# A change to a kernel

A Trainium2 kernel in Tile for eight cores. Each change is traced through the code before it is run; then its result is given, and at the end why.

## The inputs

From the reference program:

~~~python
D_MODEL = 1024
BATCH = 1
SEQ = 1024
DEPTH = 2
GRID_W = 64
CTX_LEN = 256
EPS = 1e-6
ROPE_BASE = 10000.0
CONV_CH = 256
CONV_K = 31
RET_HEADS = 4
RET_DK = 64
RET_DV = 64
RET_CHUNK = 64
MLA_HEADS = 8
MLA_Q_RANK = 256
MLA_KV_RANK = 128
MLA_NOPE = 64
MLA_ROPE = 32
MLA_V = 64
D_MIX = CONV_CH + RET_HEADS * RET_DV + MLA_HEADS * MLA_V
PROJ_SIZES = (2 * CONV_CH, RET_HEADS * RET_DK, RET_HEADS * RET_DK, RET_HEADS * RET_DV, RET_HEADS * RET_DV,
              MLA_Q_RANK, MLA_KV_RANK, MLA_ROPE)
D_IN = 2 * CONV_CH + 2 * RET_HEADS * RET_DK + 2 * RET_HEADS * RET_DV + MLA_Q_RANK + MLA_KV_RANK + MLA_ROPE
D_FF = ((8 * D_MODEL // 3 + 255) // 256) * 256
ATTN_BLOCK = 128
kernel_name = "hybrid_conv_retention_mla_dit_block"
_drawn_inputs = setup_float32
def setup_float32(seed: int = 0) -> dict:
    key = jax.random.key(0)
    ks = iter(jax.random.split(key, 32))
    L = DEPTH
    def nrm(shape, scale):
        return jax.random.normal(next(ks), shape, jnp.float32) * scale
    def gain(n):
        return 1.0 + nrm((L, n), 0.02)
    base = jnp.log1p(-jnp.power(2.0, -5.0 - jnp.arange(RET_HEADS, dtype=jnp.float32)))
    return {
        "x": nrm((BATCH, SEQ, D_MODEL), 1.0),
        "c": nrm((BATCH, D_MODEL), 1.0),
        "ctx": nrm((BATCH, CTX_LEN, D_MODEL), 1.0),
        "c_ctx": nrm((D_MODEL,), 1.0),
        "mod_w": nrm((L, D_MODEL, 6 * D_MODEL), 0.5 * D_MODEL ** -0.5),
        "mod_b": nrm((L, 6 * D_MODEL), 0.02),
        "pre1_g": gain(D_MODEL),
        "post1_g": gain(D_MODEL),
        "pre2_g": gain(D_MODEL),
        "post2_g": gain(D_MODEL),
        "w_in": nrm((L, D_MODEL, D_IN), D_MODEL ** -0.5),
        "conv_w": nrm((L, CONV_K, CONV_CH), CONV_K ** -0.5),
        "conv_b": nrm((L, CONV_CH), 0.02),
        "conv_ln_g": gain(CONV_CH),
        "conv_ln_b": nrm((L, CONV_CH), 0.02),
        "ret_log_decay": base[None, None, :] * jnp.exp(nrm((L, 2, RET_HEADS), 0.1)),
        "ret_gn_g": gain(RET_HEADS * RET_DV),
        "mla_q_norm_g": gain(MLA_Q_RANK),
        "mla_w_uq": nrm((L, MLA_Q_RANK, MLA_HEADS * (MLA_NOPE + MLA_ROPE)), MLA_Q_RANK ** -0.5),
        "mla_kv_norm_g": gain(MLA_KV_RANK),
        "mla_w_ukv": nrm((L, MLA_KV_RANK, MLA_HEADS * (MLA_NOPE + MLA_V)), MLA_KV_RANK ** -0.5),
        "w_out": nrm((L, D_MIX, D_MODEL), D_MIX ** -0.5),
        "ffn_w_in": nrm((L, D_MODEL, 2 * D_FF), D_MODEL ** -0.5),
        "ffn_w_out": nrm((L, D_FF, D_MODEL), D_FF ** -0.5),
    }
def setup_float32(seed=0):
    import zlib
    import numpy as np
    out = dict(_drawn_inputs(seed))
    spreads = {}
    factors = {'pre1_g': 4.381,
     'post1_g': 6.546,
     'pre2_g': 5.027,
     'post2_g': 6.865,
     'conv_b': 5.706,
     'conv_ln_g': 35.566,
     'conv_ln_b': 36.165,
     'ret_gn_g': 8.0,
     'mla_q_norm_g': 8.0,
     'mla_kv_norm_g': 8.0}
    for name, (base, spread) in spreads.items():
        noise = np.random.default_rng([zlib.crc32(name.encode()), seed]).standard_normal(out[name].shape)
        drawn = base * np.exp(spread * noise) if base else spread * noise
        out[name] = __import__('jax').numpy.asarray(drawn.astype(out[name].dtype))
    for name, factor in factors.items():
        out[name] = (out[name] * factor).astype(out[name].dtype)
    return out
def setup_inputs():
    return {k: jnp.asarray(v).astype(jnp.bfloat16) for k, v in setup_float32(0).items()}
~~~

## The kernel

This version passes the check below. Parts that the changes do not touch are left out, as marked.

~~~python
import numpy as np
import concourse.bass as bass
import concourse.tile as tile
from concourse import mybir
F32 = mybir.dt.float32
F16 = mybir.dt.float16
BF = mybir.dt.bfloat16
ALU = mybir.AluOpType
ACT = mybir.ActivationFunctionType
AX = mybir.AxisListType
PSUM = bass.MemoryType.PSUM
RG = [list(range(8))]
EIGHT = ("core_a", "core_b", "hbm")
D = 1024
NT = 160
NL = 128
FF = 2816
EPS = 1e-6
# ... lines 19 to 27 left out
def _tables():
# ... lines 29 to 32 left out
    for r in range(8):
# ... lines 34 to 45 left out
        def rope_tab(width, parts):
            f = width // 4
            inv = 10000.0 ** (-np.arange(f) / f)
# ... lines 49 to 66 left out
    ident = np.eye(128)
# ... lines 68 to 79 left out
def kernel(tc, ins, outs):
    nc = tc.nc
    V, S, G, T, Q = nc.vector, nc.scalar, nc.gpsimd, nc.tensor, nc.sync
    core_np, shared_np = _tables()
    FC = core_np.shape[2]
    core_tab = nc.inline_tensor(core_np, name="core_tab")
    shared_tab = nc.inline_tensor(shared_np, name="shared_tab")
    pid = nc.sync.partition_id()
    import contextlib
    es = contextlib.ExitStack()
# ... lines 90 to 109 stand in the diff
        c2 = cst.tile([128, 2], BF, name="c2")
# ... lines 111 to 118 stand in the diff
        xin = wk.tile([128, 1024], BF, tag="Pt", name="xin")
        Q.dma_start(xin[:], ins["x"][0])
        cin = wk.tile([32, 1024], BF, tag="Pt", name="cin")
        Q.dma_start(cin[:], ins["ctx"][0])
        sh = cst.tile([128, 384], F16, name="sh")
        S.dma_start(sh[:], shared_tab[:, :])
        ident, rot64, rot32 = sh[:, 0:128], sh[:, 128:256], sh[:, 256:384]
# ... lines 126 to 128 left out
        for n, nb in (("pre1_g", 8), ("post1_g", 8), ("pre2_g", 8), ("post2_g", 8), ("conv_b", 2), ("conv_ln_g", 2),
# ... lines 130 to 132 left out
            row += 2 * nb
        pb = cst.tile([96, 128], BF, name="pb")
        S.dma_start(pb[:], ins["mod_b"][:, :].rearrange("l (b p) -> (l b) p", p=128))
        pc = cst.tile([124, 128], BF, name="pc")
        S.dma_start(pc[:], ins["conv_w"][:, :, :].rearrange("l k (b p) -> (l k b) p", p=128))
# ... lines 138 to 145 stand in the diff
        RC, RS = ct[:, 2688:2848], ct[:, 2848:3008]
        MC, MS = ct[:, 3008:3168], ct[:, 3168:3328]
# ... lines 148 to 155 stand in the diff
            t = ps.tile([128, 1024], BF, tag="mm", name="tp")
            T.transpose(t[:, 0:n], src[0:n, :], identb[0:n, 0:n])
            o = cst.tile([128, n], F32, name=name)
            V.tensor_copy(o[:], t[:, 0:n])
# ... lines 160 to 166 left out
        MOD = cst.tile([128, 2, 48, 2], F32, name="MOD")
# ... lines 168 to 172 left out
        def gather(dst, src):
            with tc.collective(replica_groups=RG, shared_outs=[dst], sems=1) as cc:
                inc = cc.remote_dma_broadcast_einops(dst, src, remote_sem=cc.sems[0], repeat="R p f -> S p R f")
                cc.wait_inc(cc.sems[0], inc, acquire=[dst])
        mp0 = cst.tile([128, 32], F32, name="mp0")
        mg0 = cst.tile([128, 8, 32], F32, name="mg0")
        mod_part(0, 0, mp0[:])
        gather(mg0[:], mp0[:])
        xT = one.tile([128, 8, NT], F32, name="xT")
# ... lines 182 to 192 left out
        def par(n, l):
            r0, nb = off[n]
            return PT[:, r0 + l * nb:r0 + (l + 1) * nb]
        V.reduce_sum(MOD[:, 0, 0:16, :], mg0[:].rearrange("p r (b v) -> p b v r", v=2), axis=AX.X)
        V.tensor_tensor(MOD[:, 0, 0:16, :], MOD[:, 0, 0:16, :], MB[:, 0:16].unsqueeze(2).broadcast_to([128, 16, 2]), ALU.add)
        lg = cst.tile([128, 16], F32, name="lg")
        V.tensor_copy(lg[:], lgb[:])
        def scaled(n, l, f, name):
            o = cst.tile([128, off[n][1]], F32, name=name)
            V.tensor_scalar(o[:], par(n, l), f, None, ALU.mult)
# ... lines 203 to 220 stand in the diff
            Q.dma_start(wq, ins["mla_w_uq"][l].rearrange("(k p) n -> p k n", p=128))
            wkv_ = ring.tile([128, 2048], BF, tag="w", name="w")
            wkv = wkv_[:, 0:1024].rearrange("p (h e) -> p h e", h=8)
            Q.dma_start(wkv, ins["mla_w_ukv"][l].rearrange("p (h e) -> p h e", h=8))
            wq2 = wk.tile([128, 2, 768], BF, tag="wuq2", name="wuq2", bufs=1)
            wqv = wq.rearrange("p k (h e) -> p k h e", h=8)
            wk2 = wk.tile([128, 8, 64], BF, tag="wk2", name="wk2", bufs=1)
            G.tensor_copy(wk2[:], wkv[:, :, 0:64])
            for k in range(2):
                G.tensor_copy(wq2[:, k, 0:512].rearrange("p (h e) -> p h e", h=8), wqv[:, k, :, 0:64])
# ... lines 231 to 242 stand in the diff
            gather(mg1[:], mp1[:])
            V.reduce_sum(MOD[:, 0, 16:48, :], mg1[:, :, 0:64].rearrange("p r (b v) -> p b v r", v=2), axis=AX.X)
            V.reduce_sum(MOD[:, 1, :, :], mg1[:, :, 64:160].rearrange("p r (b v) -> p b v r", v=2), axis=AX.X)
            V.tensor_tensor(MOD[:, 0, 16:48, :], MOD[:, 0, 16:48, :], MB[:, 16:48].unsqueeze(2).broadcast_to([128, 32, 2]), ALU.add)
# ... lines 247 to 270 left out
        def build_diag(l):
            dg = one.tile([128, 31, 2, 128], F16, tag="dg", name="dg")
            for k in range(31):
                for b in range(2):
                    i = (l * 31 + k) * 2 + b
# ... lines 276 to 368 stand in the diff
                tr = mmt()
                trv = tr[:, 0:320].rearrange("p (b t) -> p b t", b=2)
                T.matmul(trv[:, :, 0:width], rot64, raw[:, :, 0:width], start=True, stop=True)
                a = wk.tile([128, 2, NT], F16, tag="ra", name="ra", bufs=1)
                V.tensor_tensor(a[:, :, 0:width], raw[:, :, 0:width], RC[:, 0:width].unsqueeze(1).broadcast_to([128, 2, width]), ALU.mult)
# ... lines 374 to 390 stand in the diff
                T.transpose(tt[:, 128 * b:128 * (b + 1)], vraw[:, b, 0:128], ident)
            V.tensor_copy(G2[:, 384:640], tt[:, 0:256])
            t = mmt()
# ... lines 394 to 407 left out
            else:
                G.memset(YP[:, :, 158:220], 0.0)
            G.tensor_copy(ev[:, 0, 0], YP[:, :, 15:30])
            G.tensor_copy(ev[:, 1, 0], YP[:, :, 128:143])
# ... lines 412 to 418 stand in the diff
            for b in range(2):
# ... lines 420 to 430 stand in the diff
                gemm8(tv[:, b, 0:W], win[512], 128 * b, 128, h, W)
            qT = wk.tile([128, 2, NT], F16, tag="qT", name="qT", bufs=1)
            rope64(tv[:, :, 0:W], qT[:, :, 0:W], 1.0, W)
            t = mmt()
# ... lines 435 to 461 left out
            ra = wk.tile([128, 2, NT], F16, tag="ra", name="ra", bufs=1)
            V.tensor_tensor(ra[:, :, 0:W], raw[:, :, 0:W], MC[:, 0:W].unsqueeze(1).broadcast_to([128, 2, W]), ALU.mult)
            rb = wk.tile([128, 2, NT], F16, tag="rb", name="rb", bufs=1)
# ... lines 465 to 475 stand in the diff
                GP1 = {0: coef_g(0, "post1_g", 16, "GP1_0"), 1: coef_g(1, "post1_g", 16, "GP1_1")}
# ... lines 477 to 571 stand in the diff
                V.tensor_copy(kvc[:, b], R2[:, :, 160 * b + 128:160 * b + 160])
                V.tensor_copy(kvc[:, 2 + b], R2[:, :, 320 + 32 * b:352 + 32 * b])
            kvcv = kvc[:].rearrange("p a r t -> p a (r t)")
# ... lines 575 to 580 left out
            acc = acct("ro")
            if not last:
                accc = acct("roc")
            for hd in range(4):
                p0, b = 64 * (hd % 2), hd // 2
# ... lines 586 to 588 left out
                for n in range(2):
                    t = stt_()
                    for i in range(4):
                        kb = 4 * n + i
# ... lines 593 to 607 left out
            ttv = tt[:, 0:320].rearrange("p (b t) -> p b t", b=2)
            for seg, (a, np_, c0) in enumerate(((acc, 128, 0), (None if last else accc, 32, 128))):
                if a is None:
                    continue
                av = a[0:np_, 0:256].rearrange("p (h e) -> p h e", h=4)
# ... lines 613 to 616 left out
                V.tensor_tensor(d[0:np_], av, mu[0:np_].broadcast_to([np_, 4, 64]), ALU.subtract)
                d2 = wk.tile([128, 4, 64], F32, tag="gd2", name="gd2", bufs=1)
                G.tensor_tensor(d2[0:np_], d[0:np_], d[0:np_], ALU.mult)
# ... lines 620 to 627 stand in the diff
                    T.transpose(ttv[:, b, c0:c0 + np_], yr[0:np_, 2 * b:2 * b + 2, :].rearrange("p h e -> p (h e)"), ident[0:np_, 0:np_])
            for b in range(2):
                V.scalar_tensor_tensor(mix[:, 2 + b, 0:W], ttv[:, b, 0:W], gn05[:, b:b + 1], sg[:, b, 0:W], ALU.mult, ALU.mult)
            for side in range(2):
# ... lines 632 to 636 left out
                for seg in range(1 if last else 2):
                    o0 = (0, 158)[seg] if side == 0 else (143, 205)[seg]
# ... lines 639 to 653 left out
            acc = acct()
            for b in range(2):
                T.matmul(acc[:, 0:W], onesm[:], cdh[:, b, 0:W], start=(b == 0), stop=(b == 1))
            acc2 = acct()
            for b in range(2):
# ... lines 659 to 669 stand in the diff
                th = wk.tile([128, NT], F32, tag="th2", name="th2")
                S.activation(th[:, 0:W], zt[:, 0:W], ACT.Tanh, scale=0.5, bias=lnb05[:, b:b + 1])
                V.tensor_scalar(zt[:, 0:W], zt[:, 0:W], 0.5, lnb05[:, b:b + 1], ALU.mult, ALU.add)
                V.scalar_tensor_tensor(mix[:, b, 0:W], th[:, 0:W], 1.0, zt[:, 0:W], ALU.add, ALU.mult)
            yp = wk.tile([128, 8, NT], F32, tag="yp", name="yp", bufs=1)
            acc = acct()
            for i in range(4):
                for m in range(2):
                    t = mmt()
                    gemm8(t[:, 0:W], wout[i], 128 * m, 128, mix, W)
# ... lines 680 to 686 stand in the diff
                for m in range(2):
                    t = mmt()
# ... lines 689 to 697 stand in the diff
            yp = wk.tile([128, 8, NT], F32, tag="yp", name="yp", bufs=1)
            acc = acct()
            for i in range(4):
                ws = [chunk(ins["ffn_w_out"][l, 128 * k0:128 * k1, 256 * i:256 * (i + 1)], k1 - k0, 256) for k0, k1 in ((0, 8), (8, 16), (16, 22))]
                for m in range(2):
                    t = mmt()
                    for k in range(22):
                        T.matmul(t[:, 0:W], ws[k // 8][:, k % 8, 128 * m:128 * m + 128], hid[:, k, 0:W], start=(k == 0), stop=(k == 21))
                    post(t[:, 0:W], 2 * i + m, GP2[l], yp, acc, W)
# ... lines 707 to 713 stand in the diff
        for hf in range(2):
            t = mmt()
            for i in range(4):
                T.transpose(t[:, 128 * i:128 * i + 128], xT[:, 4 * hf + i, 0:128], identf[:])
# ... lines 718 to 721 left out
~~~

## The check

Each version is built for the chip and then run in the instruction-level simulator with its race detector on. The run must end, and the outputs must be finite and agree with the reference within bounds. A version can fail by a data race, a semaphore race, a deadlock, NaN or inf, wrong values, a read of memory that it has not written, or a refusal by the build. The simulator fills memory that was never written with NaN and refuses most reads of bytes that still belong to an earlier tile. Tile gives a tile its slot at its first write; tiles of one tag take their slots in the order in which the code first writes them, while other ready work may be reordered; a deadlock over slots is found when the kernel is built.

## Change 1, to the kernel above

~~~diff
--- before.py
+++ after.py
@@ -90,20 +90,24 @@
     with es:
         P = lambda name, bufs=1, **k: es.enter_context(tc.tile_pool(name=name, bufs=bufs, **k))
         cst = P("cst")
-        ring = P("ring", 13)
+        ring = P("ring", 12)
         wk = P("wk", 2)
         one = P("one")
-        ps = P("ps", 4, space=PSUM)
+        ps = P("ps", 3, space=PSUM)
         pst = P("pst", 2, space=PSUM)
-        pacc = P("pacc", 2, space=PSUM)
+        pacc = P("pacc", 3, space=PSUM)
         def mmt(name="mm"):
             return ps.tile([128, 512], F32, tag="mm", name=name)
         def stt_(name="st"):
             return pst.tile([128, 512], F32, tag="st", name=name)
         def acct(name="acc"):
             return pacc.tile([128, 512], F32, tag="acc", name=name)
-        def chunk(src, nk, n):
+        def hold(w, gate):
+            if gate is not None:
+                G.tensor_copy(w[0:1, 0:1], gate)
+        def chunk(src, nk, n, gate=None):
             w = ring.tile([128, 2048], BF, tag="w", name="w")
+            hold(w, gate)
             wv = w[:, 0:nk * n].rearrange("p (k n) -> p k n", k=nk)
             Q.dma_start(wv, src.rearrange("(k p) n -> p k n", p=128))
             return wv
@@ -111,8 +115,9 @@
         Q.dma_start(c2[:, 0:1], ins["c"][0, :].rearrange("(p o) -> p o", o=1))
         Q.dma_start(c2[:, 1:2], ins["c_ctx"][:].rearrange("(p o) -> p o", o=1))
         mw = {}
-        def load_mod(l, g):
+        def load_mod(l, g, gate=None):
             w = ring.tile([128, 2048], BF, tag="w", name="w")
+            hold(w, gate)
             Q.dma_start(w[:], ins["mod_w"][l, :, 2048 * g:2048 * (g + 1)])
             mw[l, g] = w
         load_mod(0, 0)
@@ -138,8 +143,6 @@
         lgb = cst.tile([128, 16], BF, name="lgb")
         S.dma_start(lgb[:], ins["ret_log_decay"][:, :, :].rearrange("l d h -> (l d h)").rearrange("(o n) -> o n", o=1).broadcast_to([128, 16]))
         ct = cst.tile([128, FC], F16, name="ct")
-        Q.dma_start(ct[:], core_tab[bass.ds(pid, 1), :, :].rearrange("o p f -> (o p) f"))
-        o_ = 0
         dplus, dminus = ct[:, 0:1024], ct[:, 1024:2048]
         cf, cb = ct[:, 2048:2304], ct[:, 2304:2560]
         dcp, dcm = ct[:, 2560:2624], ct[:, 2624:2688]
@@ -148,8 +151,30 @@
         hm = ct[:, 3328:3344]
         identb = cst.tile([128, 128], BF, name="identb")
         V.tensor_copy(identb[:], ident)
-        ones = cst.tile([128, 128], BF, name="ones")
+        ones = cst.tile([128, 128], F16, name="ones")
         V.memset(ones[:], 1.0)
+        inv = {}
+        for n_ in (1024, 128, 256):
+            inv[n_] = cst.tile([128, 1], BF, name=f"inv{n_}")
+            V.memset(inv[n_][:], 1.0 / n_)
+        mhalf = cst.tile([128, 4], F32, name="mhalf")
+        V.memset(mhalf[:], -0.5)
+        PK = cst.tile([128, 1088], F16, name="PK")
+        PV = cst.tile([128, 8, 66], F16, name="PV")
+        KEc = cst.tile([128, 4, 256], F16, name="KEc")
+        KOc = cst.tile([128, 4, 256], F16, name="KOc")
+        VVc = cst.tile([128, 2, 8, 66], F16, name="VVc")
+        QE = cst.tile([128, 4, NT], F16, name="QE")
+        QO = cst.tile([128, 4, NT], F16, name="QO")
+        PKE = PK[:, 0:512].rearrange("p (j t) -> p j t", j=4)
+        PKO = PK[:, 512:1024].rearrange("p (j t) -> p j t", j=4)
+        for ke, ko in ((PKE, PKO), (KEc, KOc)):
+            G.memset(ke[96:128, :, :], 1.0)
+            G.memset(ko[0:32, :, :], 0.0)
+            G.memset(ko[0:1, :, :], 1.0)
+        G.memset(QO[0:32, :, :], 0.0)
+        G.memset(PV[:, :, 64:66], 1.0)
+        G.memset(VVc[:, :, :, 64:66], 1.0)
         onesm = cst.tile([128, 128], F16, name="onesm")
         V.memset(onesm[:], 1.0 / 256)
         def tr_params(src, n, name):
@@ -203,18 +228,24 @@
             return o
         def coef_a(l, gname, blk, name):
             o = cst.tile([128, 8, 2], F32, name=name)
-            V.tensor_scalar(o[:], MOD[:, l, blk:blk + 8, :], 1.0, 32.0, ALU.add, ALU.mult)
+            V.tensor_scalar(o[:], MOD[:, l, blk:blk + 8, :], 1.0, None, ALU.add)
             V.tensor_tensor(o[:], o[:], par(gname, l).unsqueeze(2).broadcast_to([128, 8, 2]), ALU.mult)
             return o
         def coef_g(l, gname, blk, name):
             o = cst.tile([128, 8, 2], F32, name=name)
-            V.tensor_scalar(o[:], MOD[:, l, blk:blk + 8, :], 32.0, None, ALU.mult)
-            V.tensor_tensor(o[:], o[:], par(gname, l).unsqueeze(2).broadcast_to([128, 8, 2]), ALU.mult)
+            V.tensor_tensor(o[:], MOD[:, l, blk:blk + 8, :], par(gname, l).unsqueeze(2).broadcast_to([128, 8, 2]), ALU.mult)
             return o
         A1 = {0: coef_a(0, "pre1_g", 8, "A1_0")}
         win_order = [(1792, 1952), (768, 1024), (1024, 1280), (1536, 1792), (512, 768), (0, 256), (256, 512), (1280, 1536)]
         def load_win(l):
             return {a: chunk(ins["w_in"][l, :, a:b], 8, b - a) for a, b in win_order}
+        def win_first():
+            out = {}
+            for i, (a, b) in enumerate(win_order):
+                out[a] = chunk(ins["w_in"][0, :, a:b], 8, b - a, gate=mg0[0:1, 0, 0:1] if i else None)
+                if i == 2:
+                    Q.dma_start(ct[:, 2688:FC], core_tab[bass.ds(pid, 1), :, 2688:FC].rearrange("o p f -> (o p) f"))
+            return out
         def load_uqkv(l):
             wq_ = ring.tile([128, 2048], BF, tag="w", name="w")
             wq = wq_[:, 0:1536].rearrange("p (k n) -> p k n", k=2)
@@ -231,12 +262,15 @@
                 for i in range(2):
                     G.tensor_copy(wq2[:, k, 512 + 128 * i:640 + 128 * i].rearrange("p (j e) -> p j e", j=4), wqv[:, k, i::2, 64:96])
             return wq2, wk2, wkv
-        win = load_win(0)
+        win = win_first()
         uqkv = load_uqkv(0)
-        for l, g in ((0, 1), (0, 2), (1, 0), (1, 1), (1, 2)):
-            load_mod(l, g)
         mp1 = cst.tile([128, 160], F32, name="mp1")
         mg1 = wk.tile([128, 8, 160], F32, tag="yp", name="mg1", bufs=1)
+        def load_rest(gate):
+            for i, (l, g) in enumerate(((0, 1), (0, 2), (1, 0), (1, 1), (1, 2))):
+                load_mod(l, g, gate)
+                if i == 1:
+                    Q.dma_start(ct[:, 0:2688], core_tab[bass.ds(pid, 1), :, 0:2688].rearrange("o p f -> (o p) f"))
         def mod_rest():
             for i, (l, g) in enumerate(((0, 1), (0, 2), (1, 0), (1, 1), (1, 2))):
                 mod_part(l, g, mp1[:, 32 * i:32 * (i + 1)])
@@ -276,93 +310,126 @@
                     e = G if (2 * k + b) % 2 else V
                     e.tensor_scalar(dg[:, k, b, :], ident, CW[:, i:i + 1], 0.5, ALU.mult, ALU.mult)
             return dg
-        def rstd_from(acc, n, width, name, eps_scale=None):
-            r = wk.tile([128, NT], F32, tag="rstd", name=name)
-            V.tensor_scalar(r[:, 0:width], acc[:, 0:width], float(n * EPS), None, ALU.add)
-            S.activation(r[:, 0:width], r[:, 0:width], ACT.Ln)
-            S.activation(r[:, 0:width], r[:, 0:width], ACT.Exp, scale=-0.5)
-            return r
+        def sums(acc, sq, b, nb, width, n):
+            T.matmul(acc[:, 0:1], sq[:, 0:128], inv[n][:], start=(b == 0), stop=(b == nb - 1 and width == 128))
+            if width > 128:
+                T.matmul(acc[:, 1:2], sq[:, 32:160], inv[n][:], start=False, stop=(b == nb - 1))
+        def rstd(acc, width, name, eps=EPS):
+            ne = 2 if width > 128 else 1
+            v = wk.tile([128, 2], F32, tag="rv", name=name)
+            V.tensor_scalar(v[:, 0:ne], acc[:, 0:ne], eps, None, ALU.add)
+            r = wk.tile([128, 2], F32, tag="rr", name=name)
+            G.tensor_tensor(r[:, 0:ne], v[:, 0:ne], mhalf[:, 0:ne], ALU.pow)
+            dgr = wk.tile([128, NT], F16, tag="dgr", name=name)
+            V.tensor_scalar(dgr[:, 0:128], ident, r[:, 0:1], None, ALU.mult)
+            if width > 128:
+                V.tensor_scalar(dgr[:, 128:160], ident[:, 96:128], r[:, 1:2], None, ALU.mult)
+            bt = stt_()
+            T.matmul(bt[:, 0:width], ones[:], dgr[:, 0:width], start=True, stop=True)
+            return bt
+        SEG = ((0, 128), (128, 160))
         def sumsq_x(width):
             acc = acct()
             for b in range(8):
                 sq = wk.tile([128, NT], BF, tag="sq", name="sq", bufs=3)
                 S.activation(sq[:, 0:width], xT[:, b, 0:width], ACT.Square)
-                T.matmul(acc[:, 0:width], ones[:], sq[:, 0:width], start=(b == 0), stop=(b == 7))
-            return rstd_from(acc, D, width, "rx")
+                sums(acc, sq, b, 8, width, 1024)
+            return rstd(acc, width, "rx")
         def modulated(A, l, shblk, width):
             r = sumsq_x(width)
             h = wk.tile([128, 8, NT], F16, tag="h", name="h", bufs=1)
             for b in range(8):
-                e = V if b % 2 == 0 else G
                 t = wk.tile([128, NT], F16, tag="ht", name="ht", bufs=3)
-                e.tensor_tensor(t[:, 0:width], xT[:, b, 0:width], r[:, 0:width], ALU.mult)
-                for v, (c0, c1) in enumerate(((0, 128), (128, 160))):
+                V.tensor_tensor(t[:, 0:width], xT[:, b, 0:width], r[:, 0:width], ALU.mult)
+                for v, (c0, c1) in enumerate(SEG):
                     if c1 > width:
                         continue
-                    e.tensor_scalar(h[:, b, c0:c1], t[:, c0:c1], A[:, b, v:v + 1], MOD[:, l, shblk + b, v:v + 1], ALU.mult, ALU.add)
+                    if b % 2:
+                        V.tensor_scalar(h[:, b, c0:c1], t[:, c0:c1], A[:, b, v:v + 1], MOD[:, l, shblk + b, v:v + 1], ALU.mult, ALU.add)
+                    else:
+                        S.activation(h[:, b, c0:c1], t[:, c0:c1], ACT.Identity, scale=A[:, b, v:v + 1], bias=MOD[:, l, shblk + b, v:v + 1])
             return h
         def gemm8(out, w, c0, m, h, width):
             for k in range(8):
                 T.matmul(out, w[:, k, c0:c0 + m], h[:, k, 0:width], start=(k == 0), stop=(k == 7))
+        def gemm_k(groups, h, width):
+            for k in range(8):
+                for outs_ in groups:
+                    for i, (out, w, c0) in enumerate(outs_):
+                        T.matmul(out, w[:, k, c0:c0 + 128], h[:, k, 0:width], start=(k == 0 and i == 0), stop=(k == 7 and i == len(outs_) - 1))
         def post(psum_blk, b, GP, yp, acc, width):
             sq = wk.tile([128, NT], BF, tag="sq", name="sq", bufs=3)
             S.activation(sq[:, 0:width], psum_blk, ACT.Square)
-            for v, (c0, c1) in enumerate(((0, 128), (128, 160))):
+            for v, (c0, c1) in enumerate(SEG):
                 if c1 > width:
                     continue
                 V.tensor_scalar(yp[:, b, c0:c1], psum_blk[:, c0:c1], GP[:, b, v:v + 1], None, ALU.mult)
-            T.matmul(acc[:, 0:width], ones[:], sq[:, 0:width], start=(b == 0), stop=(b == 7))
-        def residual(yp, acc, width):
-            r = rstd_from(acc, D, width, "ry")
+            sums(acc, sq, b, 8, width, 1024)
+        def residual(yp, acc, width, eps=EPS):
+            r = rstd(acc, width, "ry", eps)
+            rs = wk.tile([128, NT], F32, tag="rs", name="rs", bufs=1)
+            S.copy(rs[:, 0:width], r[:, 0:width])
             for b in range(8):
-                e = V if b % 2 == 0 else G
-                e.tensor_tensor(yp[:, b, 0:width], yp[:, b, 0:width], r[:, 0:width], ALU.mult)
+                e, rr = (G, rs) if b in (2, 4, 7) else (V, r)
+                e.tensor_tensor(yp[:, b, 0:width], yp[:, b, 0:width], rr[:, 0:width], ALU.mult)
                 e.tensor_tensor(xT[:, b, 0:width], xT[:, b, 0:width], yp[:, b, 0:width], ALU.add)
         for l in range(2):
             last = l == 1
             W = NL if last else NT
-            qg = scaled("mla_q_norm_g", l, 16.0, f"qg{l}")
-            kvg = scaled("mla_kv_norm_g", l, 128.0 ** 0.5, f"kvg{l}")
+            qg = par("mla_q_norm_g", l)
+            kvg = par("mla_kv_norm_g", l)
             gn05 = scaled("ret_gn_g", l, 0.5, f"gn05{l}")
             lnb05 = scaled("conv_ln_b", l, 0.5, f"lnb05{l}")
+            wuq, wk2, wukv = uqkv
             h = modulated(A1[l], l, 0, NT)
-            KE = one.tile([128, 4, 1280], F16, tag="KE", name="KE")
-            KO = one.tile([128, 4, 1280], F16, tag="KO", name="KO")
-            VV = one.tile([128, 10, 8, 66], F16, tag="VV", name="VV")
-            QE = one.tile([128, 4, NT], F16, tag="QE", name="QE")
-            QO = one.tile([128, 4, NT], F16, tag="QO", name="QO")
-            G.memset(KE[96:97, :, :], 1.0)
-            G.memset(KO[0:32, :, :], 0.0)
-            G.memset(KO[0:1, :, :], 1.0)
-            G.memset(VV[:, :, :, 64:66], 1.0)
-            G1 = wk.tile([128, 320], F16, tag="G1", name="G1", bufs=1)
             G2 = wk.tile([128, 760], F16, tag="G2", name="G2", bufs=1)
-            R1 = one.tile([128, 8, 320], F16, tag="R1", name="R1")
+            RK = one.tile([128, 8, 1088], F16, tag="RK", name="RK")
+            RV = one.tile([128, 8, 8, 66], F16, tag="RV", name="RV")
             R2 = one.tile([128, 8, 760], F16, tag="R2", name="R2")
             w = win[1792]
             krw = wk.tile([128, 8, 4, 32], BF, tag="krw", name="krw", bufs=1)
             G.tensor_copy(krw[:], w[:, :, 128:160].unsqueeze(2).broadcast_to([128, 8, 4, 32]))
-            t = mmt()
-            gemm8(t[:, 0:NT], w, 0, 128, h, NT)
+            krwv = krw[:].rearrange("p k j e -> p k (j e)")
+            t, tkk, tvv = mmt(), mmt(), mmt()
+            two = lambda q: q[:, 0:320].rearrange("p (b t) -> p b t", b=2)
+            tv, tkv, tvw = two(t), two(tkk), two(tvv)
+            gemm_k([[(tv[:, 0], w, 0), (tv[:, 1], krwv, 0)],
+                    [(tkv[:, 0], win[768], 0), (tkv[:, 1], win[768], 128)],
+                    [(tvw[:, 0], win[1024], 0), (tvw[:, 1], win[1024], 128)]], h, NT)
             sq = wk.tile([128, NT], BF, tag="sq", name="sq", bufs=3)
-            S.activation(sq[:], t[:, 0:NT], ACT.Square)
+            S.activation(sq[:], tv[:, 0], ACT.Square)
             acc = acct()
-            T.matmul(acc[:, 0:NT], ones[:], sq[:], start=True, stop=True)
-            t2 = mmt()
-            for k in range(8):
-                T.matmul(t2[:, 0:NT], krw[:, k, :, :], h[:, k, :], start=(k == 0), stop=(k == 7))
-            r = rstd_from(acc, 128, NT, "rckv")
-            V.scalar_tensor_tensor(G1[:, 0:160], t[:, 0:NT], kvg[:, 0:1], r[:], ALU.mult, ALU.mult)
+            sums(acc, sq, 0, 1, NT, 128)
+            r = rstd(acc, NT, "rckv")
             krr = wk.tile([128, NT], F16, tag="krr", name="krr", bufs=1)
-            S.copy(krr[:], t2[:, 0:NT])
-            t3 = mmt()
+            S.copy(krr[:], tv[:, 1])
+            t3 = acct()
             T.matmul(t3[:, 0:NT], rot32, krr[:], start=True, stop=True)
-            ta = wk.tile([128, NT], F32, tag="ta", name="ta", bufs=1)
-            V.tensor_tensor(ta[:], t2[:, 0:NT], MC, ALU.mult)
-            tb = wk.tile([128, NT], F32, tag="tb", name="tb", bufs=1)
+            ckf = wk.tile([128, NT], F32, tag="ckf", name="ckf", bufs=1)
+            V.tensor_scalar(ckf[:], tv[:, 0], kvg[:, 0:1], None, ALU.mult)
+            ckn = wk.tile([128, NT], F16, tag="ckn", name="ckn", bufs=1)
+            V.tensor_tensor(ckn[:], ckf[:], r[:, 0:NT], ALU.mult)
+            t4 = acct()
+            for j in range(4):
+                T.matmul(t4[:, 128 * j:128 * j + 128], wk2[:, 2 * j:2 * j + 2, :], ckn[:, 0:128], start=True, stop=True)
+            t5 = acct()
+            T.matmul(t5[:], ckn[:, 0:128], wukv[:, :, 64:128], start=True, stop=True)
+            ta = wk.tile([128, NT], F16, tag="ta", name="ta", bufs=1)
+            V.tensor_tensor(ta[:], krr[:], MC, ALU.mult)
+            tb = wk.tile([128, NT], F16, tag="tb", name="tb", bufs=1)
             V.tensor_tensor(tb[:], t3[:, 0:NT], MS, ALU.mult)
-            V.tensor_tensor(G1[:, 160:320], ta[:], tb[:], ALU.add)
-            gather(R1[:], G1[:])
+            kro = wk.tile([128, NT], F16, tag="kro", name="kro", bufs=1)
+            V.tensor_tensor(kro[:], ta[:], tb[:], ALU.add)
+            V.tensor_copy(PKE[64:96], kro[64:96, 0:128].unsqueeze(1).broadcast_to([32, 4, 128]))
+            V.tensor_copy(PKO[32:64], kro[32:64, 0:128].unsqueeze(1).broadcast_to([32, 4, 128]))
+            G.tensor_copy(PK[:, 1056:1088], kro[:, 128:160])
+            G.tensor_copy(PK[:, 1024:1056], ckn[:, 128:160])
+            t4v = t4[:].rearrange("p (j t) -> p j t", j=4)
+            S.copy(PKE[0:64], t4v[0:64])
+            V.tensor_copy(PKO[64:128], t4v[64:128])
+            gather(RK[:], PK[:])
+            S.copy(PV[:, :, 0:64], t5[:].rearrange("p (h e) -> p h e", h=8))
+            gather(RV[:].rearrange("p r h e -> p r (h e)"), PV[:].rearrange("p h e -> p (h e)"))
             def rope64(src, dst, scale, width):
                 raw = wk.tile([128, 2, NT], F16, tag="raw", name="raw", bufs=1)
                 S.activation(raw[:, :, 0:width], src, ACT.Copy, scale=scale)
@@ -374,17 +441,9 @@
                 b = wk.tile([128, 2, NT], F16, tag="rb", name="rb", bufs=1)
                 V.tensor_tensor(b[:, :, 0:width], trv[:, :, 0:width], RS[:, 0:width].unsqueeze(1).broadcast_to([128, 2, width]), ALU.mult)
                 V.tensor_tensor(dst, a[:, :, 0:width], b[:, :, 0:width], ALU.add)
-            t = mmt()
-            tv = t[:, 0:320].rearrange("p (b t) -> p b t", b=2)
-            for b in range(2):
-                gemm8(tv[:, b, :], win[768], 128 * b, 128, h, NT)
-            rope64(tv, G2[:, 0:320].rearrange("p (b t) -> p b t", b=2), 0.125, NT)
-            t = mmt()
-            tv = t[:, 0:320].rearrange("p (b t) -> p b t", b=2)
-            for b in range(2):
-                gemm8(tv[:, b, :], win[1024], 128 * b, 128, h, NT)
+            rope64(tkv, G2[:, 0:320].rearrange("p (b t) -> p b t", b=2), 0.125, NT)
             vraw = wk.tile([128, 2, NT], F16, tag="vraw", name="vraw", bufs=1)
-            S.copy(vraw[:], tv)
+            S.copy(vraw[:], tvw)
             G.tensor_copy(G2[:, 320:384].rearrange("p (b t) -> p b t", b=2), vraw[:, :, 128:160])
             tt = ps.tile([128, 1024], F16, tag="mm", name="tp")
             for b in range(2):
@@ -412,7 +471,6 @@
             G.tensor_copy(ev[:, 0, 1], YP[:, :, 173:188])
             G.tensor_copy(ev[:, 1, 1], YP[:, :, 190:205])
             gather(R2[:], G2[:])
-            wuq, wk2, wukv = uqkv
             t = mmt()
             tcq = t[:, 0:320].rearrange("p (b t) -> p b t", b=2)
             acc = acct()
@@ -420,11 +478,13 @@
                 gemm8(tcq[:, b, 0:W], win[1536], 128 * b, 128, h, W)
                 sq = wk.tile([128, NT], BF, tag="sq", name="sq", bufs=3)
                 S.activation(sq[:, 0:W], tcq[:, b, 0:W], ACT.Square)
-                T.matmul(acc[:, 0:W], ones[:], sq[:, 0:W], start=(b == 0), stop=(b == 1))
-            r = rstd_from(acc, 256, W, "rcq")
+                sums(acc, sq, b, 2, W, 256)
+            r = rstd(acc, W, "rcq")
             cqn = wk.tile([128, 2, NT], F16, tag="cqn", name="cqn", bufs=1)
             for b in range(2):
-                V.scalar_tensor_tensor(cqn[:, b, 0:W], tcq[:, b, 0:W], qg[:, b:b + 1], r[:, 0:W], ALU.mult, ALU.mult)
+                cqf = wk.tile([128, NT], F32, tag="cqf", name="cqf")
+                V.tensor_scalar(cqf[:, 0:W], tcq[:, b, 0:W], qg[:, b:b + 1], None, ALU.mult)
+                V.tensor_tensor(cqn[:, b, 0:W], cqf[:, 0:W], r[:, 0:W], ALU.mult)
             t = mmt()
             tv = t[:, 0:320].rearrange("p (b t) -> p b t", b=2)
             for b in range(2):
@@ -465,11 +525,12 @@
             V.tensor_tensor(rb[:, :, 0:W], tv[:, :, 0:W], MS[:, 0:W].unsqueeze(1).broadcast_to([128, 2, W]), ALU.mult)
             rq = wk.tile([128, 2, NT], F16, tag="rq", name="rq", bufs=1)
             V.tensor_tensor(rq[:, :, 0:W], ra[:, :, 0:W], rb[:, :, 0:W], ALU.add)
-            G.memset(QO[0:32, :, :], 0.0)
+            G.memset(QO[0:1, :, :], 0.0)
             for j in range(4):
                 G.tensor_copy(QE[64:96, j, 0:W], rq[32 * j:32 * j + 32, 0, 0:W])
                 G.tensor_copy(QO[32:64, j, 0:W], rq[32 * j:32 * j + 32, 1, 0:W])
             if l == 0:
+                load_rest(RK[0:1, 7, 0:1])
                 Mk = build_mask(0)
                 dg = build_diag(0)
                 mod_rest()
@@ -477,95 +538,114 @@
                 A2 = {0: coef_a(0, "pre2_g", 32, "A2_0"), 1: coef_a(1, "pre2_g", 32, "A2_1")}
                 GP2 = {0: coef_g(0, "post2_g", 40, "GP2_0"), 1: coef_g(1, "post2_g", 40, "GP2_1")}
                 A1[1] = coef_a(1, "pre1_g", 8, "A1_1")
-            wout = [chunk(ins["w_out"][l, :, 256 * i:256 * (i + 1)], 8, 256) for i in range(4)]
+            wout = [chunk(ins["w_out"][l, :, 256 * i:256 * (i + 1)], 8, 256, gate=R2[0:1, 7, 0:1]) for i in range(4)]
             ckc = wk.tile([128, 8, 32], F16, tag="ckc", name="ckc", bufs=1)
-            V.tensor_copy(ckc[:], R1[:, :, 128:160])
+            V.tensor_copy(ckc[:], RK[:, :, 1024:1056])
             ckcv = ckc[:].rearrange("p r t -> p (r t)")
-            for j in range(4):
-                wkp = wk2[:, 2 * j:2 * j + 2, :]
-                for n, (c0, c1) in enumerate(((0, 512), (512, 1024), (1024, 1280))):
-                    t = mmt()
-                    rhs = R1[:, 4 * n:4 * n + 4, 0:128] if n < 2 else ckcv
-                    T.matmul(t[:, 0:c1 - c0], wkp, rhs, start=True, stop=True)
-                    S.copy(KE[0:64, j, c0:c1], t[0:64, 0:c1 - c0])
-                    S.copy(KO[64:128, j, c0:c1], t[64:128, 0:c1 - c0])
-                for (KT, p0) in ((KE, 64), (KO, 32)):
-                    e = G if p0 == 64 else V
-                    e.tensor_copy(KT[p0:p0 + 32, j, 0:1024].rearrange("p (r t) -> p r t", r=8), R1[p0:p0 + 32, :, 160:288])
-                    e.tensor_copy(KT[p0:p0 + 32, j, 1024:1280].rearrange("p (r t) -> p r t", r=8), R1[p0:p0 + 32, :, 288:320])
-            wv = wukv[:, :, 64:128]
-            for kb in range(10):
+            V.tensor_copy(KEc[64:96].rearrange("p j (r t) -> p j r t", r=8), RK[64:96, :, 1056:1088].unsqueeze(1).broadcast_to([32, 4, 8, 32]))
+            V.tensor_copy(KOc[32:64].rearrange("p j (r t) -> p j r t", r=8), RK[32:64, :, 1056:1088].unsqueeze(1).broadcast_to([32, 4, 8, 32]))
+            for n in range(2):
                 t = mmt()
-                lhsT = R1[:, kb, 0:128] if kb < 8 else ckcv[:, 128 * (kb - 8):128 * (kb - 8) + 128]
-                T.matmul(t[:], lhsT, wv, start=True, stop=True)
-                V.tensor_copy(VV[:, kb, :, 0:64], t[:].rearrange("p (h e) -> p h e", h=8))
+                for i in range(2):
+                    T.matmul(t[:, 256 * i:256 * i + 256], wk2[:, 4 * n + 2 * i:4 * n + 2 * i + 2, :], ckcv, start=True, stop=True)
+                tq = t[:].rearrange("p (j t) -> p j t", j=2)
+                S.copy(KEc[0:64, 2 * n:2 * n + 2], tq[0:64])
+                S.copy(KOc[64:128, 2 * n:2 * n + 2], tq[64:128])
+            for kb in range(2):
+                t = mmt()
+                T.matmul(t[:], ckcv[:, 128 * kb:128 * kb + 128], wukv[:, :, 64:128], start=True, stop=True)
+                S.copy(VVc[:, kb, :, 0:64], t[:].rearrange("p (h e) -> p h e", h=8))
             mix = wk.tile([128, 8, NT], F16, tag="mix", name="mix", bufs=1)
             att = wk.tile([128, 8, 64], F16, tag="att", name="att", bufs=1)
-            attc = wk.tile([32, 8, 64], F16, tag="attc", name="attc", bufs=1)
+            attc = wk.tile([64, 4, 64], F16, tag="attc", name="attc", bufs=1)
             negm = wk.tile([128, 8], F16, tag="negm", name="negm", bufs=1)
             negc = wk.tile([128, 2], F16, tag="negc", name="negc", bufs=1)
-            for par_, (KT, QT, kr0, row0) in enumerate(((KE, QE, 96, 96), (KO, QO, 128, 0))):
-                mx = wk.tile([128, 4, 3], F32, tag="mx", name="mx")
-                for j in range(4):
-                    for n, (c0, c1) in enumerate(((0, 512), (512, 1024), (1024, 1280))):
+            mx = wk.tile([128, 8, 3], F32, tag="mx", name="mx", bufs=1)
+            accs = [acct("av0"), acct("av1")]
+            accc = None if last else acct("avc")
+            SIDE = ((KEc, QE, 96, 96, 97, 0), (KOc, QO, 128, 0, 128, 512))
+            def score_max(par_, js):
+                Kc, QT, kr0, row0, kr1, o0 = SIDE[par_]
+                for j in js:
+                    i8 = 4 * par_ + j
+                    for n in range(3):
                         t = mmt()
-                        T.matmul(t[:, 0:c1 - c0], QT[0:kr0, j, 0:128], KT[0:kr0, j, c0:c1], start=True, stop=True)
-                        V.reduce_max(mx[:, j, n:n + 1], t[:, 0:c1 - c0], axis=AX.X)
-                nm = negm[:, 4 * par_:4 * par_ + 4]
-                V.tensor_reduce(nm, mx[:], AX.X, ALU.max, negate=True)
-                if not last:
-                    t = mmt()
-                    for j in range(4):
-                        T.matmul(t[32 * j:32 * j + 32, 0:256], QT[0:kr0, j, 128:160], KT[0:kr0, j, 1024:1280], start=True, stop=True, tile_position=(0, 32 * j))
-                    V.tensor_reduce(negc[:, par_:par_ + 1], t[:, 0:256], AX.X, ALU.max, negate=True)
+                        if n < 2:
+                            rhs, nn = RK[0:kr0, 4 * n:4 * n + 4, o0 + 128 * j:o0 + 128 * j + 128], 512
+                        else:
+                            rhs, nn = Kc[0:kr0, j, :], 256
+                        T.matmul(t[:, 0:nn], QT[0:kr0, j, 0:128], rhs, start=True, stop=True)
+                        V.reduce_max(mx[:, i8, n:n + 1], t[:, 0:nn], axis=AX.X)
+                i8 = 4 * par_ + js[0]
+                nm = negm[:, i8:i8 + len(js)]
+                V.tensor_reduce(nm, mx[:, i8:i8 + len(js), :], AX.X, ALU.max, negate=True)
+                t = mmt()
+                for i in range(len(js)):
+                    T.matmul(t[row0:row0 + 1, 128 * i:128 * i + 128], nm[:, i:i + 1], ident, start=True, stop=True, tile_position=(0, row0))
+                S.copy(QT[row0:row0 + 1, js[0]:js[-1] + 1, 0:128], t[row0:row0 + 1, 0:128 * len(js)].rearrange("p (j t) -> p j t", j=len(js)))
+            def score_max_ctx(par_):
+                Kc, QT, kr0, row0, kr1, o0 = SIDE[par_]
                 t = mmt()
                 for j in range(4):
-                    T.matmul(t[row0:row0 + 1, 128 * j:128 * j + 128], nm[:, j:j + 1], ident, start=True, stop=True, tile_position=(0, row0))
-                S.copy(QT[row0:row0 + 1, :, 0:128], t[row0:row0 + 1, 0:512].rearrange("p (j t) -> p j t", j=4))
-                if not last:
-                    t = mmt()
-                    T.matmul(t[row0:row0 + 1, 0:128], negc[:, par_:par_ + 1], ident, start=True, stop=True, tile_position=(0, row0))
-                    S.copy(QT[row0:row0 + 1, :, 128:160], t[row0:row0 + 1, 0:128].rearrange("p (j t) -> p j t", j=4))
-                kr1 = 97 if par_ == 0 else 128
-                acc = acct("av")
-                accv = acc[:, 0:264].rearrange("p (j e) -> p j e", j=4)
-                if not last:
-                    accc = acct("avc")
-                    acccv = accc[0:32, 0:264].rearrange("p (j e) -> p j e", j=4)
-                for j in range(4):
+                    T.matmul(t[32 * j:32 * j + 32, 0:256], QT[0:kr0, j, 128:160], Kc[0:kr0, j, :], start=True, stop=True, tile_position=(0, 32 * j))
+                V.tensor_reduce(negc[:, par_:par_ + 1], t[:, 0:256], AX.X, ALU.max, negate=True)
+                t = mmt()
+                T.matmul(t[row0:row0 + 1, 0:128], negc[:, par_:par_ + 1], ident, start=True, stop=True, tile_position=(0, row0))
+                S.copy(QT[row0:row0 + 1, :, 128:160], t[row0:row0 + 1, 0:128].rearrange("p (j t) -> p j t", j=4))
+            def attend(par_, js):
+                Kc, QT, kr0, row0, kr1, o0 = SIDE[par_]
+                accv = accs[par_][:, 0:264].rearrange("p (j e) -> p j e", j=4)
+                for j in js:
                     hh = 2 * j + par_
                     Pt = wk.tile([128, MW], F16, tag="Pt", name="Pt")
+                    pv = Pt[:, 1024:1344].rearrange("p (b t) -> p b t", b=2)
+                    t = stt_()
+                    tv = t[:, 0:320].rearrange("p (b t) -> p b t", b=2)
+                    for i in range(2):
+                        T.matmul(tv[:, i, 0:W], Kc[0:kr1, j, 128 * i:128 * i + 128], QT[0:kr1, j, 0:W], start=True, stop=True)
+                    S.activation(pv[:, :, 0:W], tv[:, :, 0:W], ACT.Exp)
                     for n in range(2):
                         t = stt_()
                         for i in range(4):
                             kb = 4 * n + i
-                            T.matmul(t[:, 128 * i:128 * i + 128], KT[0:kr1, j, 128 * kb:128 * kb + 128], QT[0:kr1, j, 0:128], start=True, stop=True)
+                            T.matmul(t[:, 128 * i:128 * i + 128], RK[0:kr1, kb, o0 + 128 * j:o0 + 128 * j + 128], QT[0:kr1, j, 0:128], start=True, stop=True)
                         S.activation(Pt[:, 512 * n:512 * n + 512], t[:], ACT.Exp)
-                    t = stt_()
-                    tv = t[:, 0:320].rearrange("p (b t) -> p b t", b=2)
-                    pv = Pt[:, 1024:1344].rearrange("p (b t) -> p b t", b=2)
-                    for i in range(2):
-                        T.matmul(tv[:, i, 0:W], KT[0:kr1, j, 1024 + 128 * i:1152 + 128 * i], QT[0:kr1, j, 0:W], start=True, stop=True)
-                    S.activation(pv[:, :, 0:W], tv[:, :, 0:W], ACT.Exp)
-                    for kb in range(10):
-                        lhsT = Pt[:, 128 * kb:128 * kb + 128] if kb < 8 else pv[:, kb - 8, 0:128]
-                        T.matmul(accv[:, j, 0:65], lhsT, VV[:, kb, hh, 0:65], start=(kb == 0), stop=(kb == 9))
+                    for kb in (8, 9):
+                        T.matmul(accv[:, j, 0:65], pv[:, kb - 8, 0:128], VVc[:, kb - 8, hh, 0:65], start=(kb == 8 and j == 0), stop=False)
                     if not last:
+                        av = accc[32 * par_:32 * par_ + 32, 0:264].rearrange("p (j e) -> p j e", j=4)
                         for kb in (8, 9):
-                            T.matmul(acccv[:, j, 0:65], pv[:, kb - 8, 128:160], VV[:, kb, hh, 0:65], start=(kb == 8), stop=(kb == 9))
+                            T.matmul(av[:, j, 0:65], pv[:, kb - 8, 128:160], VVc[:, kb - 8, hh, 0:65], start=(kb == 8 and j == 0), stop=(kb == 9 and j == 3), tile_position=(0, 32 * par_))
+                    for kb in range(8):
+                        T.matmul(accv[:, j, 0:65], Pt[:, 128 * kb:128 * kb + 128], RV[:, kb, hh, 0:65], start=False, stop=(kb == 7 and j == 3))
+            def finish(a, np0, np_, dst, par_):
+                accv = a[np0:np0 + np_, 0:264].rearrange("p (j e) -> p j e", j=4)
                 rc = wk.tile([128, 4, 1], F32, tag="rc", name="rc")
-                V.reciprocal(rc[:], accv[:, :, 64:65])
-                V.tensor_tensor(att[:, par_::2, :], accv[:, :, 0:64], rc[:].broadcast_to([128, 4, 64]), ALU.mult)
-                if not last:
-                    rcc = wk.tile([32, 4, 1], F32, tag="rcc", name="rcc")
-                    V.reciprocal(rcc[:], acccv[:, :, 64:65])
-                    V.tensor_tensor(attc[:, par_::2, :], acccv[:, :, 0:64], rcc[:].broadcast_to([32, 4, 64]), ALU.mult)
+                V.reciprocal(rc[np0:np0 + np_], accv[:, :, 64:65])
+                V.tensor_tensor(dst, accv[:, :, 0:64], rc[np0:np0 + np_].broadcast_to([np_, 4, 64]), ALU.mult)
+            steps = [(0, (0, 1)), (0, (2, 3)), (1, (0, 1)), (1, (2, 3))]
+            if not last:
+                score_max_ctx(0)
+            score_max(*steps[0])
+            for i, st in enumerate(steps):
+                if i + 1 < 4:
+                    if i == 1 and not last:
+                        score_max_ctx(1)
+                    score_max(*steps[i + 1])
+                attend(*st)
+                if i == 1:
+                    finish(accs[0], 0, 128, att[:, 0::2, :], 0)
+            finish(accs[1], 0, 128, att[:, 1::2, :], 1)
+            if not last:
+                for p_ in range(2):
+                    finish(accc, 32 * p_, 32, attc[32 * p_:32 * p_ + 32, :, :], p_)
             tt = ps.tile([128, 1024], F16, tag="mm", name="tp")
             ttv = tt[:, 0:640].rearrange("p (b t) -> p b t", b=4)
             for b in range(4):
                 T.transpose(ttv[:, b, 0:128], att[:, 2 * b:2 * b + 2, :].rearrange("p h e -> p (h e)"), ident)
                 if not last:
-                    T.transpose(ttv[:, b, 128:160], attc[:, 2 * b:2 * b + 2, :].rearrange("p h e -> p (h e)"), ident[0:32, 0:32])
+                    for p_ in range(2):
+                        T.transpose(ttv[64 * p_:64 * p_ + 64, b, 128:160], attc[32 * p_:32 * p_ + 32, b, :], ident[32 * p_:32 * p_ + 32, 32 * p_:32 * p_ + 32], tile_position=(32 * p_, 64 * p_))
             V.tensor_copy(mix[:, 4:8, 0:W], ttv[:, :, 0:W])
             kvc = wk.tile([128, 4, 8, 32], F16, tag="kvc", name="kvc", bufs=1)
             for b in range(2):
@@ -620,8 +700,9 @@
                 vr = wk.tile([128, 4, 1], F32, tag="vr", name="vr")
                 V.reduce_sum(vr[0:np_], d2[0:np_], axis=AX.X)
                 V.tensor_scalar(vr[0:np_], vr[0:np_], 1.0 / 64, EPS, ALU.mult, ALU.add)
-                S.activation(vr[0:np_], vr[0:np_], ACT.Ln)
-                S.activation(vr[0:np_], vr[0:np_], ACT.Exp, scale=-0.5)
+                vq = wk.tile([128, 4, 1], F32, tag="vq", name="vq")
+                G.tensor_tensor(vq[0:np_], vr[0:np_], mhalf[0:np_, :].unsqueeze(2), ALU.pow)
+                vr = vq
                 yr = wk.tile([128, 4, 64], F16, tag="yr", name="yr", bufs=1)
                 V.tensor_tensor(yr[0:np_], d[0:np_], vr[0:np_].broadcast_to([np_, 4, 64]), ALU.mult)
                 for b in range(2):
@@ -659,11 +740,8 @@
                 V.tensor_tensor(cd[:, b, 0:W], cd[:, b, 0:W], acc[:, 0:W], ALU.subtract)
                 sq = wk.tile([128, NT], BF, tag="sq", name="sq", bufs=3)
                 S.activation(sq[:, 0:W], cd[:, b, 0:W], ACT.Square)
-                T.matmul(acc2[:, 0:W], ones[:], sq[:, 0:W], start=(b == 0), stop=(b == 1))
-            r = wk.tile([128, NT], F32, tag="rstd", name="rln")
-            V.tensor_scalar(r[:, 0:W], acc2[:, 0:W], 1.0 / 256, EPS, ALU.mult, ALU.add)
-            S.activation(r[:, 0:W], r[:, 0:W], ACT.Ln)
-            S.activation(r[:, 0:W], r[:, 0:W], ACT.Exp, scale=-0.5)
+                sums(acc2, sq, b, 2, W, 256)
+            r = rstd(acc2, W, "rln")
             for b in range(2):
                 zt = wk.tile([128, NT], F32, tag="zt", name="zt")
                 V.scalar_tensor_tensor(zt[:, 0:W], cd[:, b, 0:W], par("conv_ln_g", l)[:, b:b + 1], r[:, 0:W], ALU.mult, ALU.mult)
@@ -680,7 +758,7 @@
                     post(t[:, 0:W], 2 * i + m, GP1[l], yp, acc, W)
             residual(yp, acc, W)
             h = modulated(A2[l], l, 24, W)
-            hid = one.tile([128, 22, NT], F16, tag="KE", name="hid")
+            hid = one.tile([128, 22, NT], F16, tag="RK", name="hid")
             for c in range(11):
                 wu = chunk(ins["ffn_w_in"][l, :, 256 * c:256 * (c + 1)], 8, 256)
                 wg = chunk(ins["ffn_w_in"][l, :, FF + 256 * c:FF + 256 * (c + 1)], 8, 256)
@@ -689,9 +767,11 @@
                     tv = t[:, 0:320].rearrange("p (b t) -> p b t", b=2)
                     gemm8(tv[:, 1, 0:W], wg, 128 * m, 128, h, W)
                     gemm8(tv[:, 0, 0:W], wu, 128 * m, 128, h, W)
-                    s_ = wk.tile([128, NT], F16, tag="silu", name="silu", bufs=3)
-                    S.activation(s_[:, 0:W], tv[:, 1, 0:W], ACT.Silu)
-                    V.tensor_tensor(hid[:, 2 * c + m, 0:W], tv[:, 0, 0:W], s_[:, 0:W], ALU.mult)
+                    s_ = wk.tile([128, NT], F32, tag="silu", name="silu", bufs=3)
+                    S.activation(s_[:, 0:W], tv[:, 1, 0:W], ACT.Tanh, scale=0.5)
+                    s2 = wk.tile([128, NT], F32, tag="silu2", name="silu2", bufs=3)
+                    V.scalar_tensor_tensor(s2[:, 0:W], s_[:, 0:W], 1.0, tv[:, 1, 0:W], ALU.add, ALU.mult)
+                    V.tensor_tensor(hid[:, 2 * c + m, 0:W], tv[:, 0, 0:W], s2[:, 0:W], ALU.mult)
             if not last:
                 Mk = build_mask(1)
                 dg = build_diag(1)
@@ -707,7 +787,7 @@
             if not last:
                 win = load_win(1)
                 uqkv = load_uqkv(1)
-            residual(yp, acc, W)
+            residual(yp, acc, W, 4 * EPS)
         fo = wk.tile([128, 1024], BF, tag="Pt", name="fo")
         identf = cst.tile([128, 128], F32, name="identf")
         V.tensor_copy(identf[:], ident)
~~~

### Trace

1. Hunks in order.
- Pools: ring 13→12, `ps` 4→3, `pacc` 2→3 (3+2+3 = 8 banks). `hold`/`gate` is added to `chunk` and `load_mod`.
- The `ct` load is removed here and split in two, one part in `win_first`, one in `load_rest`.
- `ones` becomes F16. New constants: `inv`, `mhalf`, `PK`, `PV`, `KEc`, `KOc`, `VVc`, `QE`, `QO`, with memsets.
- `coef_*` lose the factor 32; `win_first` and `load_rest` are new.
- `sums`/`rstd` replace `rstd_from`; `modulated`, `post`, `residual` and `gemm_k` follow.
- K and V are projected before the gather: `RK`, `RV`. `rope64` takes `tkv`; the cq norm changes.
- Attention is split into score, attend and finish; `attc` becomes [64,4,64] with tiled transposes.
- Group norm and conv norm use pow; `hid` takes tag "RK"; Silu becomes Tanh; the last residual uses `4 * EPS`.

2. Can the ring of 12 lock? First writes: mod(0,0) takes slot 0, eight `win` chunks 1–8, uq 9, ukv 10. `load_rest` takes 11 and four freed slots; mod(0,0), win[1792], win[768] and win[1024] alone leave four, and their printed readers precede it. `wout` needs four more; win 1536, 512, 0 and 256 alone leave four, all projections earlier in the code. FFN chunks take freed slots too; ukv's last reader is the `VVc` matmul, before the FFN. For layer 1, 8+2 chunks fit in 12, and `wout` reuses two free slots, then freed ones. Nothing waits on a later owner.

3. Does `hold` close a cycle on Pool? `G.tensor_copy(w[0:1, 0:1], gate)` waits for `mg0`, `RK` or `R2`, each gathered earlier in the code from data that needs none of the gated chunks. The gate of `win_first` skips i = 0. The DMA then overwrites the same element, so it is an ordered write after write. Gate sources are written by their gathers.

4. Is `ct` read before it is loaded? Columns 2688:FC arrive in `win_first`, before the printed uses of RC, RS, MC, MS. Columns 0:2688 arrive in `load_rest`, immediately before `build_mask(0)`. Whether a left-out line reads `cf` or `dcp` earlier cannot be seen; no printed line does.

5. `sums`: at b=0, `acc[:, 0:1]` has start and clears the bank's bits; `acc[:, 1:2]` has start=False, finds its bit clear and overwrites. For b=1..7 both add. This is the shared-bank idiom of the Trainium skill's page "PSUM — Partial Sum Buffer": first_mm only on the first matmul issued. Column 1 holds tokens 32..159. `ident[:, 96:128]` times `r[:, 1:2]` puts partition 96+j into column 128+j, and 32+96+j is token 128+j. The ones matmul spreads r over all partitions. 1/128, 1/256 and 1/1024 are exact in BF.

6. `r` is now PSUM. Does any Vector instruction get two PSUM tensors? `xT*r`, `ckf*r`, `cqf*r`, `cd*r` and `yp*r` each have one. Pool in `residual` takes `rs`, the SBUF copy, so it never touches PSUM. `s2` reads `tv` with SBUF `s_`; `hid` reads `tv` with SBUF `s2`. The Pool pow reads `v`/`vr` and `mhalf`, all F32 in SBUF with equal shapes ([128,ne] or [np_,4,1]); the Trainium skill does not say whether Pool's tensor_tensor has pow.

7. Scales. Formerly rsqrt(sum + n·eps) was multiplied by sqrt(n); now it is rsqrt(mean + eps) times 1, so dropping 32, 16 and sqrt(128) agrees. `(tanh(z/2)+1)*z` is 2·silu, the FFN output doubles, its mean square is times 4, and `4 * EPS` cancels exactly. F16 `hid` doubled stays in the thousands at most for these gains. F16 rounding of r costs about 5e-4 relative.

8. `gemm_k`, k=0: bank t gets start for i=0 only; i=1 overwrites on clear bits; k=1..7 add to both. Three mm slots are all held by t, tkk, tvv. Next mm owner is `tr` in `rope64`, which can take t's slot: its readers are sq, krr and ckf, all before. `tt` can take tkk's, read by the `raw` activation; the next can take tvv's, read by `vraw`. Accumulators: acc, t3, t4, then t5 takes acc's slot, freed by rstd's first add. `bt` has two st slots and its readers come before the next pair. No slot cycle shows.

9. Are all bytes of the gather sources written? PKE: 0:64 from t4, 64:96 from kro, 96:128 memset. PKO: 0:32 zero with row 0 one, 32:64 kro, 64:128 t4. PK 1024:1056 is ckn and 1056:1088 kro. PV: 0:64 from t5, 64:66 memset. The size 512+512+64 = 1088 matches RK. KEc, KOc and VVc fill the same way.

10. Can peers write layer 1's `RK` while `hid` of layer 0 is still read from that slot? The gather names `shared_outs=[dst]` and `acquire=[dst]`; a collective has ready signals that peers wait for, so dst must be released locally first.

11. `QO` row 0 must be zero when maxima are taken. `G.memset(QO[0:1, :, :], 0.0)` resets it every layer; step (1,(0,1)) writes row 0 for j=0,1 only, step (1,(2,3)) reads j=2,3, still zero. `score_max_ctx(1)` reads columns 128:160, also zero. QE with kr0=96 excludes row 96; attend with kr1=97 includes it after the copy.

12. `attend`: bank av0 starts at kb=8, j=0; j=1 opens with clear bits and overwrites; j=2,3 come in a later step without start, likewise; the last is kb=7, j=3. `accc`: par 0 writes quadrant 0 and par 1 quadrant 1, each start clearing only its own quadrant. av0, avc, av1 use exactly 3 acc slots, and no other acct is taken in between. RV's rank kb matches RK's rank kb.

13. Tail transposes: `attc[32p:32p+32, b, :]` is [32,64] with out `ttv[64p:64p+64, b, 128:160]`, and tile position (32p, 64p) matches the start partitions. Head 2b+p lands at partition 64p, as the 128-token transposes place it. Do two row tiles collide in one bank? Row tile 0 writes partitions 0–63, row tile 32 writes 64–127: the same bank but different quadrants. The PSUM page measures a collision for row tiles on one bank × quadrant, yet quotes the vendor against different row tiles in one bank at all. Queue order alone separates them. The neighbouring full transposes use all rows, so overlap is possible only between p=0 and p=1. No memory is shared by the two; this stays a residual doubt, not a found fault.

14. `finish` keeps rc, accv and dst on equal partitions (0, or 32p). Pair ranges with KEc[64:96] and KOc[32:64] start on legal quadrants with source equal to destination. SBUF shrinks: KE, KO, VV and R1 (36160 bytes) leave, RK and RV (25856) enter, beside smaller constants and one ring slot fewer.

15. Forecast: nothing certain fails. The riskiest new access is the row-tiled transpose pair into `tt`, closed by disjoint quadrants through `64 * p_`; next are the Pool pow and the left-out readers of `ct`. A pass is expected, with a PSUM conflict as the leading alternative.

Verdict before the run: it passes the check (chance of passing: 73 in 100).

### Result

The version passed the check.

## Why change 1 passed

A near version produced NaN or inf:

~~~text
concourse.bass_interp.WorkerFailure: Worker process crashed during simulation: 1 (exit code 1), 2 (exit code 1), 3 (exit code 1), 4 (exit code 1), 5 (exit code 1), 6 (exit code 1), 7 (exit code 1), 8 (exit code 1)
Worker 1 raised bass_rust.NonfiniteError: dt.float32@st_3471_set:[[512, 128], [160, 2], [1, 128]]_acted has 3512 nonfinite elements, 10.7177734375%
(The other workers' errors are in this exception's `raised`, and on stderr.)
~~~

From that version to this one:

~~~diff
--- before.py
+++ after.py
@@ -526,4 +526,5 @@
             rq = wk.tile([128, 2, NT], F16, tag="rq", name="rq", bufs=1)
             V.tensor_tensor(rq[:, :, 0:W], ra[:, :, 0:W], rb[:, :, 0:W], ALU.add)
+            G.memset(QO[0:1, :, :], 0.0)
             for j in range(4):
                 G.tensor_copy(QE[64:96, j, 0:W], rq[32 * j:32 * j + 32, 0, 0:W])
~~~

`QO` became one constant tile, zeroed at the top by `G.memset(QO[0:32, :, :], 0.0)`, and is reused by both layers. Row 0 is a working row: `score_max` copies the negated maxima into it, and `KOc` and the gathered `PKO` hold 1.0 there. The odd side takes its maxima with `kr0` = 128, so row 0 takes part in that matmul and must be zero first. `G.memset(QO[0:1, :, :], 0.0)` restores it in each layer; the rule comes from the code.

The near version lacks exactly that line. In layer 1 the measured maximum is m1 − m0, with m0 left from layer 0. The new row is m0 − m1, so `attend` exponentiates s − m1 + m0 instead of s − m1, and the exponent can reach m0. The message fits: its pattern `[160, 2], [1, 128]` is `tv[:, :, 0:W]` with W = 128, the context Exp of layer 1, and 3512 of 128 × 256 = 32768 is 10.7177734375 %. It does not name the side; it is the odd one, since the only line that differs writes `QO`, and `SIDE` gives the even side `QE`, whose maxima stop before row 96 (`kr0` = 96). In the kernel before the change, `G.memset(QO[0:32, :, :], 0.0)` in each layer gave the same protection.

The trace in hindsight. The forecast was right. Step 11 decided it: it names row 0, the per-layer memset and the j ranges still zero when read, though step 15 ranked other accesses as riskier. Step 3 says too much: `G2`, the source of `R2`, is made from `win[768]` and `win[1024]`, which are themselves gated on `mg0`. What holds is that no gate needs a chunk that it holds back, so its conclusion stands. Rechecked: 36160 against 25856 bytes, 1088 columns, and the factor 4 in `4 * EPS`.

Step 4 (earlier readers of `ct`) and step 2 (readers of `win[0]` and `win[256]`) rested on left-out lines; step 10 on a guess about ready signals; step 7's size of `hid` on a guess. The pass settles for the simulator that the Pool pow builds and that the row-tiled transposes raise nothing; on a chip both are not run.

To carry over. When a tile rebuilt in every layer becomes a constant that is zeroed once, find each row that the loop later overwrites and check that it is reset before the next layer's first read of it.
